# A change to a kernel

A Trainium2 kernel in Tile. Each change is traced through the code before it is run; then its result is given, and at the end why.

## The inputs

From the reference program:

~~~python
D_MODEL = 2048
BATCH = 1
SEQ = 128
DEPTH = 2
DEC_BATCH = 1
DEC_SEQ = 128
PAST_LEN = 128
GRID_W = 64
H_RET = 8
DK_RET = 128
DV_RET = 128
D_RET = H_RET * DV_RET
H_ATT = 8
H_KV = 2
G_ATT = H_ATT // H_KV
DH_ATT = 128
D_ATT = H_ATT * DH_ATT
D_MIX = D_RET + D_ATT
D_IN = 2 * H_RET * DK_RET + 2 * H_RET * DV_RET + H_ATT * DH_ATT + 2 * H_KV * DH_ATT
WINDOW = 128
BLOCK = 128
D_FF = 5632
CONV_W = 3
N_MOD = 6
ROPE_BASE = 10000.0
EPS = 1e-6
NEG_INF = -1e30
kernel_name = "hybrid_retention_swa_prefix_dit_step"
_drawn_inputs = setup_inputs
def setup_inputs(seed: int = 0) -> dict:
    key = jax.random.key(seed)
    ks = jax.random.split(key, 20)
    f32 = jnp.float32
    nrm = lambda k, shape, s: jax.random.normal(k, shape, f32) * s
    base_decay = jnp.log1p(-(2.0 ** (-5.0 - jnp.arange(H_RET, dtype=f32))))
    return {
        "x_prompt": nrm(ks[0], (BATCH, SEQ, D_MODEL), 1.0),
        "x_sample": nrm(ks[1], (DEC_BATCH, DEC_SEQ, D_MODEL), 1.0),
        "cache_k": nrm(ks[2], (DEC_BATCH, DEPTH, H_KV, PAST_LEN, DH_ATT), 1.0),
        "cache_v": nrm(ks[3], (DEC_BATCH, DEPTH, H_KV, PAST_LEN, DH_ATT), 1.0),
        "state_ret": nrm(ks[4], (DEC_BATCH, DEPTH, 2, H_RET, DK_RET, DV_RET), 0.1),
        "c": nrm(ks[5], (DEC_BATCH, D_MODEL), 1.0),
        "c_ctx": nrm(ks[6], (D_MODEL,), 1.0),
        "w_mod": nrm(ks[7], (DEPTH, D_MODEL, N_MOD * D_MODEL), 0.5 * D_MODEL ** -0.5),
        "b_mod": nrm(ks[8], (DEPTH, N_MOD * D_MODEL), 0.02),
        "w_in": nrm(ks[9], (DEPTH, D_MODEL, D_IN), D_MODEL ** -0.5),
        "w_out": nrm(ks[10], (DEPTH, D_MIX, D_MODEL), D_MIX ** -0.5),
        "ret_log_decay": base_decay * (1.0 + nrm(ks[11], (DEPTH, 2, H_RET), 0.05)),
        "ret_gn": 1.0 + nrm(ks[12], (DEPTH, D_RET), 0.02),
        "att_sink": nrm(ks[13], (DEPTH, H_ATT), 0.5),
        "w_up": nrm(ks[14], (DEPTH, D_MODEL, 2 * D_FF), D_MODEL ** -0.5),
        "conv_w": nrm(ks[15], (DEPTH, CONV_W, 2 * D_FF), CONV_W ** -0.5),
        "conv_b": nrm(ks[16], (DEPTH, 2 * D_FF), 0.02),
        "w_down": nrm(ks[17], (DEPTH, D_FF, D_MODEL), D_FF ** -0.5),
        "final_gain": 1.0 + nrm(ks[18], (D_MODEL,), 0.02),
    }
def setup_inputs(seed=0):
    import zlib
    import numpy as np
    out = dict(_drawn_inputs(seed))
    spreads = {}
    factors = {'cache_k': 2.903,
     'state_ret': 2.98,
     'ret_gn': 8.0,
     'att_sink': 8.0,
     'conv_b': 7.386,
     'final_gain': 2.843}
    for name, (base, spread) in spreads.items():
        noise = np.random.default_rng([zlib.crc32(name.encode()), seed]).standard_normal(out[name].shape)
        drawn = base * np.exp(spread * noise) if base else spread * noise
        out[name] = __import__('jax').numpy.asarray(drawn.astype(out[name].dtype))
    for name, factor in factors.items():
        out[name] = (out[name] * factor).astype(out[name].dtype)
    return out
~~~

## The kernel

This version passes the check below.

~~~python
from collections import deque
from contextlib import ExitStack
import concourse.bass as bass
import concourse.tile as tile
from concourse import mybir
from concourse._compat import with_exitstack
F32 = mybir.dt.float32
F32R = mybir.dt.float32r
BF16 = mybir.dt.bfloat16
AF = mybir.ActivationFunctionType
ALU = mybir.AluOpType
AX = mybir.AxisListType
P = 128
D = 2048
KC = D // P
DEPTH = 2
NH = 8
FF = 5632
FC = FF // P
EPS = 1e-6
SCALE = 128 ** -0.5
PIECE = 8
UNIT = 8
MUNIT = 16
LOOK = 3
RAWB = 5
MODB = 3
THIRDS = ((0, 16), (16, 16), (32, 12))
_C = {}
_n = 0
for _name, _w in (("ident", 128), ("bmod", DEPTH * 96), ("perm", 128), ("cos", 128), ("sin", 128), ("diff", 128),
                  ("idx", 4), ("convw", DEPTH * 3 * 2 * FC),
                  ("convb", DEPTH * 2 * FC), ("gn", DEPTH * NH), ("gain", KC), ("sink", DEPTH * NH),
                  ("lgd", DEPTH * 2 * NH)):
    _C[_name] = (_n, _w)
    _n += _w
NCST = _n
WIDE = 8
WNAME = {"kv": "w_in", "q": "w_in", "ret": "w_in", "out": "w_out", "up": "w_up", "down": "w_down"}
def build_work():
    groups, items = [], []
    def add(kind, l, ns, kcs, **kw):
        groups.append(dict(kind=kind, l=l, ns=ns, kcs=kcs, key=f"{WNAME[kind]}{l}", parts=1, **kw))
        return len(groups) - 1
    def item(gi, kcs, part=0, major=0):
        order = [(i, kc) for kc in kcs[:major] for i in range(4)]
        order += [(i, kc) for i in range(4) for kc in kcs[major:]]
        items.append(dict(g=gi, order=order, part=part))
    def duo(ga, gb):
        order = [(i, kc) for kc in full[:12] for i in range(8)]
        order += [(i + k, kc) for i in range(0, 8, 2) for k in range(2) for kc in full[12:]]
        items.append(dict(g=ga, gb=gb, order=order, part=0))
    full = list(range(KC))
    mix = list(range(8, 16)) + list(range(8))
    for l in range(DEPTH):
        heads = [add("kv", l, [40, 41, 42, 43], full)]
        heads += [add("q", l, [32 + 4 * g + i for i in range(4)], full, g=g) for g in range(2)]
        heads += [add("ret", l, [h, 8 + h, 16 + h, 24 + h], full, h=h) for h in range(NH)]
        if l == 0:
            for q in range(3):
                for gi in heads[:WIDE]:
                    groups[gi]["parts"] = 4
                    item(gi, full[4 * q:4 * q + 4], q)
            for i in (0, 1, 2, 8, 3, 4, 9, 5, 6, 7, 10):
                item(heads[i], full[12:] if i < WIDE else full, 3 if i < WIDE else 0)
        else:
            duo(heads[0], heads[1])
            for gi in heads[2:]:
                item(gi, full)
        for j in range(4):
            item(add("out", l, [4 * j + i for i in range(4)], mix), mix, major=12 if j == 0 else 0)
        for t, (c0, nc_) in enumerate(THIRDS):
            for c in range(c0, c0 + nc_, 2):
                gi = add("up", l, [c, FC + c, c + 1, FC + c + 1], full, c=c, c0=c0)
                if c == 2:
                    duo(gi - 1, gi)
                elif c > 2:
                    item(gi, full)
            kcs = list(range(nc_))
            for j in range(4):
                gi = add("down", l, [4 * j + i for i in range(4)], kcs, c0=c0, last=t == len(THIRDS) - 1)
                item(gi, kcs, major=nc_ - 4 if j == 0 else 0)
    pieces, units, length = [], [], {}
    for it in items:
        g = groups[it["g"]]
        key = g["key"]
        for a in range(0, len(it["order"]), PIECE):
            if not units or units[-1]["key"] != key or units[-1]["n"] == UNIT:
                if units:
                    pieces[-1]["lastp"] = True
                units.append(dict(key=key, n=0, off=length.get(key, 0), tiles=[]))
            u = units[-1]
            tiles = it["order"][a:a + PIECE]
            pieces.append(dict(u=len(units) - 1, a=u["n"], it=it, first=a == 0, tiles=tiles, lastp=False))
            base = g.get("c0", 0) if g["kind"] == "down" else 0
            ns = g["ns"] + (groups[it["gb"]]["ns"] if "gb" in it else [])
            u["tiles"] += [(base + kc, ns[n]) for n, kc in tiles]
            u["n"] += PIECE
            length[key] = length.get(key, 0) + PIECE
    pieces[-1]["lastp"] = True
    return groups, items, pieces, units, length
MU = KC * KC // MUNIT
PESEQ = [(0, 2), (0, 3)]
QSTART = [(0, 1 - i // 2, b) for b in range(4) for i in (0, 2)]
QMID = [(1, 2, 1), (1, 2, 2), (1, 2, 3)]
QNORM = {("up", 0): (0, 5, 0), ("kv", 1): (1, 2, 0), ("up", 1): (1, 5, 0)}
QSEQ = QSTART + QMID + list(QNORM.values())
DVESEQ = [(l, v, u) for l, v, n in ((0, 4, 0), (0, 5, 4), (1, 1, 0), (1, 0, 0), (1, 4, 0), (1, 3, 0), (1, 5, 4))
          for u in range(n, KC)]
DSHARE = {"kv": 0.38, "q": 0.38, "ret": 0.38, "out": 0.42, "up": 0.36, "down": 0.42}
@with_exitstack
def body(ctx: ExitStack, tc: tile.TileContext, io):
    nc = tc.nc
    groups, items, pieces, units, _ = build_work()
    events = []
    mods = [("mod", (l, v, u)) for l, v in PESEQ for u in range(MU)]
    mods += [("modq", (*q, h)) for q in QMID for h in range(MU // 4)]
    dots = [(*d, k) for d in DVESEQ for k in range(2)]
    issued = [0, 0]
    gstart = {}
    for j, p in enumerate(pieces):
        g = groups[p["it"]["g"]]
        gstart.setdefault((g["kind"], g["l"]), j)
        g.setdefault("first", j)
    def mod_event():
        if issued[0] < len(mods):
            events.append(mods[issued[0]])
            issued[0] += 1
    def dot_event():
        if issued[1] < len(dots):
            l, v, u, k = dots[issued[1]]
            events.append(("dot", (l, v, u, k)))
            if (u, k) == (KC - 1, 1):
                events.append(("dend", (l, v)))
            issued[1] += 1
    ahead = 3 * 2 * WIDE
    knots = [(ahead - 5, 0), (gstart["out", 0], 3 * MU // 2), (gstart["up", 0] - 6, 2 * MU), (gstart["kv", 1] + 16, 2 * MU),
             (gstart["out", 1] - 2, 11 * MU // 4)]
    def quota(j, knots):
        if j <= knots[0][0]:
            return 0
        for (a, x), (b, y) in zip(knots, knots[1:]):
            if j <= b:
                return x + (y - x) * (j - a) // (b - a)
        return knots[-1][1]
    first_use = {0: "kv", 1: "kv", 2: "out", 3: "up", 4: "up", 5: "down"}
    due = [gstart[first_use[v], l] - 6 for l, v, u, k in dots]
    room = [0.0] * len(pieces)
    for j, p in enumerate(pieces):
        g = groups[p["it"]["g"]]
        ends = any(gstart[k] - 6 < j <= gstart[k] + 12 for k in QNORM)
        if not ends:
            if j >= gstart["out", 0]:
                room[j] = DSHARE[g["kind"]]
            elif j >= ahead or j >= 2 * WIDE and j % (2 * WIDE) >= 11:
                room[j] = 0.3
    plan, credit, nd = [0] * len(pieces), 0.0, 0
    for j in range(len(pieces)):
        while nd < len(dots) and due[nd] <= j:
            plan[j], nd = plan[j] + 1, nd + 1
        rate = max([sum(x <= d for x in due[nd:]) / max(sum(room[j:d]), 0.1) for d in sorted(set(due[nd:]))], default=0)
        credit = min(credit + room[j] * rate, 2.0)
        if room[j] and nd < len(dots) and (nd % 2 or credit >= 1):
            plan[j], credit, nd = 1, credit - 1, nd + 1
        if j + 1 < len(pieces) and room[j] and not room[j + 1] and nd % 2:
            plan[j], nd = plan[j] + 1, nd + 1
    def startup(b, i):
        for h in range(MU // 8):
            events.append(("modq", (0, 1 - i // 2, b, MU // 8 * (i % 2) + h)))
    for i in range(4):
        startup(0, i)
        if i == 1:
            events.append(("norm1", None))
        if i == 2:
            events.append(("norm2", None))
    events.append(("hu", (0, 0, range(0, 4))))
    events.append(("fin", None))
    events.append(("presplit", 1))
    events.append(("h", (0, 0, range(0, 4))))
    events.append(("presplit", LOOK))
    events.append(("tables", 0))
    nq = 2 * WIDE
    for j, p in enumerate(pieces):
        g = groups[p["it"]["g"]]
        kind, l = g["kind"], g["l"]
        if "gb" in p["it"] and p["first"]:
            w = 0 if kind == "kv" else 1
            start = j
            q = QNORM[kind, l]
            events.append(("modq", (*q, 1)))
            events.append(("norm1", None))
            for h in range(2, 4):
                events.append(("modq", (*q, h)))
            events.append(("norm2", None))
            for k in range(2):
                events.append(("h", (l, w, range(k, k + 1))))
            chunks = deque(range(2, KC))
        for (k, n), q in QNORM.items():
            if j == gstart[k, n] - 4:
                events.append(("modq", (*q, 0)))
        hs = []
        if "gb" in p["it"]:
            if (j - start) % 3 != 2:
                for _ in range(2):
                    if chunks:
                        hs.append(chunks.popleft())
            if hs:
                hs = (l, w, hs)
        events.append(("piece", (j, hs)))
        if j < 3 * nq:
            q, i = divmod(j, nq)
            if i in (0, 4, 7, 10):
                startup(q + 1, (0, 4, 7, 10).index(i))
            if i == 11:
                events.append(("fin", None))
            if i in (11, 13):
                events.append(("h2", (0, 0, 4 * q + i - 7)))
        if j >= ahead - 5 and not hs and issued[0] + 1 < quota(j, knots):
            mod_event()
            mod_event()
        for _ in range(plan[j]):
            dot_event()
    events.append(("norm1", None))
    events.append(("norm2", None))
    loads = {"main": [("main", i) for i in range(len(units))], "mod": []}
    def need(key):
        if key not in loads["mod"]:
            loads["mod"].append(key)
    for ev, arg in events:
        if ev in ("mod", "modq"):
            need((ev, arg))
        elif ev == "dot":
            need(("dot", arg[:3]))
    one = ctx.enter_context(tc.tile_pool(name="one", bufs=1))
    wp = ctx.enter_context(tc.tile_pool(name="wp", bufs=RAWB))
    vp = ctx.enter_context(tc.tile_pool(name="vp", bufs=MODB))
    sp_ = ctx.enter_context(tc.tile_pool(name="split", bufs=LOOK + 1))
    gp = ctx.enter_context(tc.tile_pool(name="grp", bufs=11))
    tp = ctx.enter_context(tc.tile_pool(name="tmp", bufs=1))
    ps_m = ctx.enter_context(tc.tile_pool(name="ps_m", bufs=5, space=bass.MemoryType.PSUM))
    ps_x = ctx.enter_context(tc.tile_pool(name="ps_x", bufs=2, space=bass.MemoryType.PSUM))
    ps_d = ctx.enter_context(tc.tile_pool(name="ps_d", bufs=1, space=bass.MemoryType.PSUM))
    cst = one.tile([P, NCST], F32, name="cst")
    xT = one.tile([P, KC, 256], F32, name="xT")
    hT = one.tile([P, KC, 512], F32R, name="hT")
    sc = one.tile([P, 2 * KC + 30], F32, name="sc")
    ones = one.tile([P, P], F32, name="ones")
    mean = one.tile([P, 1], F32, name="mean")
    mhalf = one.tile([P, 2], F32, name="mhalf")
    acc = one.tile([P, 2, D], F32, name="cbc")
    hua = one.tile([P, 4, 256], F32, name="hua")
    ssq = one.tile([P, 256], F32, name="ssq")
    rb = one.tile([P, 256], F32, name="rb")
    KT = one.tile([P, 2, 3, P], F32, name="KT")
    vtok = one.tile([P, 3, 2, P], F32, name="vtok")
    Dt = one.tile([P, NH, P], F32, name="Dt")
    dec = one.tile([P, 4, NH], F32, name="dec")
    def C(name, lo=0, n=None):
        o, w = _C[name]
        n = w - lo if n is None else n
        return cst[:, o + lo:o + lo + n]
    ident = C("ident")
    def aux():
        return ps_x.tile([P, 512], F32, tag="x", name="aux")
    modT = {}
    raw, nload, held = {}, {"main": 0, "mod": 0}, {"main": 0, "mod": 0}
    def pump():
        while nload["mod"] < len(loads["mod"]) and held["mod"] < MODB:
            key = loads["mod"][nload["mod"]]
            t = vp.tile([P, MUNIT * P], F32, tag="vec", name="vec")
            src = io["w_" + key[0]]
            if key[0] == "dot":
                at = (DVESEQ.index(key[1]),)
            else:
                at = ((PESEQ if key[0] == "mod" else QSEQ).index(key[1][:-1]), key[1][-1])
            for i in at:
                src = src[i]
            nc.sync.dma_start(t, src)
            raw[key] = t
            nload["mod"] += 1
            held["mod"] += 1
        while nload["main"] < len(units) and held["main"] < RAWB and nload["mod"] >= MU // 2:
            i = nload["main"]
            u = units[i]
            n = u["n"] * P
            t = wp.tile([P, UNIT * P], F32, tag="raw", name="raw")
            src = io[u["key"]][u["off"] * P * P:(u["off"] + u["n"]) * P * P]
            nc.sync.dma_start(t[:, :n], src.rearrange("(p f) -> p f", p=P))
            raw["main", i] = t
            nload["main"] += 1
            held["main"] += 1
    def done(key):
        held["main" if key[0] == "main" else "mod"] -= 1
        del raw[key]
        pump()
    md = [None]
    for l in range(DEPTH):
        modT[l] = one.tile([P, 6, KC, 2], F32, tag="modT", name="modT", bufs=2)
    def new_mod():
        md[0] = ps_d.tile([P, 512], F32, name="md")
    def close_mod(ps, l, v, b=None):
        mod_fin()
        ev = tp.tile([P, 512], F32, tag="t2", name="mev", bufs=4)
        nc.scalar.copy(ev, ps)
        def fin(ps):
            if b is None:
                dst = modT[l][:, v, :, :]
                bias = C("bmod", l * 96 + v * KC, KC).rearrange("p (j c) -> p c j", j=4)
                nc.vector.tensor_tensor(dst.rearrange("p (j c) s -> p c j s", j=4),
                                        ps.rearrange("p (c j s) -> p c j s", c=4, j=4)[:, :, :, 0:2],
                                        bias.unsqueeze(3).to_broadcast([P, 4, 4, 2]), op=ALU.add)
            else:
                dst = modT[l][:, v, 4 * b:4 * b + 4, :]
                nc.vector.tensor_reduce(dst, ps.rearrange("p (c j s) -> p c s j", c=4, j=4)[:, :, 0:2, :], axis=AX.X,
                                        op=ALU.add)
                bias = C("bmod", l * 96 + v * KC + 4 * b, 4)
                nc.vector.tensor_tensor(dst, dst, bias.unsqueeze(2).to_broadcast([P, 4, 2]), op=ALU.add)
            if v in (1, 4):
                nc.vector.tensor_scalar_add(dst, dst, 1.0)
        pend.append((fin, ev))
    def emit_modq(l, v, b, h):
        key = ("modq", (l, v, b, h))
        t = raw[key]
        if h == 0:
            new_mod()
        nk = 4 * KC // MU
        for i in range(nk):
            kc = nk * h + i
            j = kc % 4
            nc.tensor.matmul(md[0][32 * j:32 * j + 32, :], sc[:, 2 * kc:2 * kc + 32], t[:, 512 * i:512 * i + 512],
                             start=kc < 4, stop=kc >= 12)
        done(key)
        if h == MU // 4 - 1:
            close_mod(md[0], l, v, b)
    def emit_mod(l, v, u):
        key = ("mod", (l, v, u))
        t = raw[key]
        if u == 0:
            new_mod()
        for j in range(4):
            nc.tensor.matmul(md[0][32 * j:32 * j + 32, :], sc[:, 2 * u:2 * u + 32], t[:, 512 * j:512 * j + 512],
                             start=u == 0, stop=u == MU - 1)
        done(key)
        if u == MU - 1:
            close_mod(md[0], l, v)
    def emit_dot(l, v, u, k):
        key = ("dot", (l, v, u))
        nc.vector.scalar_tensor_tensor(hua.rearrange("p c t -> p (c t)").bitcast(BF16), raw[key], 1.0, acc[:, k, :],
                                       op0=ALU.mult, op1=ALU.mult, accum_out=modT[l][:, v, u, k:k + 1])
        if k == 1:
            done(key)
    def end_dots(l, v):
        u = min(d[2] for d in DVESEQ if d[:2] == (l, v))
        dst = modT[l][:, v, u:, :]
        bias = C("bmod", l * 96 + v * KC + u, KC - u)
        nc.vector.tensor_tensor(dst, dst, bias.unsqueeze(2).to_broadcast([P, KC - u, 2]), op=ALU.add)
        if v in (1, 4):
            nc.vector.tensor_scalar_add(dst, dst, 1.0)
    def cond_task():
        nc.scalar.dma_start(acc, io["cb"])
        for _ in range(4):
            yield
        for k in range(2):
            for i in range(2):
                c = acc[:, k, 1024 * i:1024 * i + 1024]
                nc.scalar.activation(c, c, AF.Silu)
            yield
    pend = []
    def mod_fin():
        if not pend:
            return
        fin, ev = pend.pop()
        ps = aux()
        for i in range(4):
            nc.tensor.transpose(ps[:, P * i:P * i + P], ev[:, P * i:P * i + P], ident)
        fin(ps)
    side = deque()
    def step_side():
        mod_fin()
        while side:
            t = side[0]
            if len(side) > 1 and t[1] and side[1][1] and t[2] > side[1][2] + 3:
                t = side[1]
            try:
                next(t[0])
                t[2] += 1
                return
            except StopIteration:
                side.remove(t)
    def add_side(task, twin=False):
        side.append([task, twin, 0])
    hi_t, lo_t = {}, {}
    nsplit = [0]
    def split_upto(n):
        while nsplit[0] < min(n, len(pieces)):
            j = nsplit[0]
            p = pieces[j]
            key = ("main", p["u"])
            r = raw[key][:, p["a"] * P:(p["a"] + PIECE) * P]
            hi = sp_.tile([P, PIECE * P], F32R, tag="hi", name="hi")
            lo = sp_.tile([P, PIECE * P], F32R, tag="lo", name="lo")
            nc.scalar.copy(hi, r)
            nc.vector.tensor_tensor(lo, r, hi.bitcast(F32), op=ALU.subtract)
            hi_t[j], lo_t[j] = hi, lo
            if p["lastp"]:
                done(key)
            nsplit[0] += 1
    def square(kc):
        x = xT[:, kc, :]
        if kc == 0:
            nc.scalar.activation(ssq, x, AF.Square)
        else:
            t = tp.tile([P, 256], F32, tag="t1", name="sq", bufs=3)
            nc.scalar.activation(t, x, AF.Square)
            if kc == KC - 1:
                diag[0] = t
            else:
                nc.vector.tensor_tensor(ssq, ssq, t, op=ALU.add)
    def chunks(t):
        return t.rearrange("p s (k t) -> p (s k) t", t=256)
    def square_out(kc):
        square(kc)
        nc.scalar.activation(chunks(acc)[:, kc, :], xT[:, kc, :], AF.Copy, scale=C("gain", kc, 1))
    def once(f, *args):
        f(*args)
        yield
    diag = [None]
    def norm1():
        ps = aux()
        for s in range(2):
            for t in (ssq, diag[0]):
                nc.tensor.matmul(ps[:, s:s + 1], t[:, P * s:P * s + P], mean, start=t is ssq, stop=t is not ssq)
        ms = tp.tile([P, 2], F32, tag="ms", name="ms")
        nc.vector.tensor_scalar_add(ms, ps[:, 0:2], EPS)
        rs = tp.tile([P, 2], F32, tag="rs", name="rs")
        nc.gpsimd.tensor_tensor(rs, ms, mhalf, op=ALU.pow)
        dg = tp.tile([P, 256], F32, tag="t1", name="dg", bufs=3)
        nc.vector.tensor_scalar_mul(dg[:, 0:P], ident, rs[:, 0:1])
        nc.scalar.activation(dg[:, P:256], ident, AF.Copy, scale=rs[:, 1:2])
        diag[0] = dg
    def norm2():
        ps = aux()
        nc.tensor.matmul(ps[:, 0:256], ones, diag[0], start=True, stop=True)
        nc.scalar.copy(rb, ps[:, 0:256])
        return ps
    hu = {}
    def emit_hu(l, w, kcs, ahead=True):
        m = modT[l]
        for kc in kcs:
            if ahead:
                u = hua[:, kc % 4, :]
            else:
                u = tp.tile([P, 256], F32, tag="t1", name="hu", bufs=3)
            hu[kc] = u
            for s in range(2):
                a = slice(P * s, P * s + P)
                nc.vector.scalar_tensor_tensor(u[:, a], xT[:, kc, a], m[:, 3 * w + 1, kc, s:s + 1], rb[:, a],
                                               op0=ALU.mult, op1=ALU.mult)
    def emit_h2(l, w, kc, between=lambda: None):
        m = modT[l]
        t = tp.tile([P, 2, 256], F32, tag="t2", name="ht", bufs=4)
        nc.vector.tensor_tensor(t, xT[:, kc:kc + 2, :], rb.unsqueeze(1).to_broadcast([P, 2, 256]), op=ALU.mult)
        between()
        for i in range(2):
            for s in range(2):
                a = slice(P * s, P * s + P)
                nc.scalar.activation(t[:, i, a], t[:, i, a], AF.Identity, bias=m[:, 3 * w, kc + i, s:s + 1],
                                     scale=m[:, 3 * w + 1, kc + i, s:s + 1])
        hi = hT[:, kc:kc + 2, 0:256]
        nc.scalar.copy(hi, t)
        nc.vector.tensor_tensor(hT[:, kc:kc + 2, 256:512], t, hi.bitcast(F32), op=ALU.subtract)
    def emit_h(l, w, kcs, between=None):
        m = modT[l]
        emit_hu(l, w, [kc for kc in kcs if kc not in hu], ahead=False)
        us = [hu.pop(kc) for kc in kcs]
        if between:
            between()
        for kc, u in zip(kcs, us):
            for s in range(2):
                a = slice(P * s, P * s + P)
                sh = m[:, 3 * w, kc, s:s + 1]
                nc.scalar.activation(hT[:, kc, a], u[:, a], AF.Identity, bias=sh)
        for kc, u in zip(kcs, us):
            for s in range(2):
                a = slice(P * s, P * s + P)
                sh = m[:, 3 * w, kc, s:s + 1]
                nc.vector.scalar_tensor_tensor(hT[:, kc, 256 + P * s:384 + P * s], u[:, a], sh,
                                               hT[:, kc, a].bitcast(F32), op0=ALU.add, op1=ALU.subtract)
    cur = {}
    def emit_piece(j):
        p = pieces[j]
        it = p["it"]
        gi = it["g"]
        g = groups[gi]
        if g["parts"] > 1:
            wide_piece(j, p, gi, g)
            return
        if "gb" in it:
            duo_piece(j, p, it)
            return
        if p["first"]:
            cur.clear()
            cur["ps"] = [None] * 4
            cur["n"] = [0] * 4
        nk = len(it["order"]) // 4
        fin = []
        c = cur["n"]
        for i, (n, kc) in enumerate(p["tiles"]):
            single = g["ns"][n] >= KC - 2 and last_add(g)
            if halves(j, g):
                src = Y(kc) if g["kind"] == "down" else hT[:, kc, :]
                if cur["ps"][n] is None:
                    cur["ps"][n] = ps_m.tile([P, 512], F32, tag="m", name="acc")
                out = cur["ps"][n]
                c[n] += 1
                nc.tensor.matmul(out, hi_t[j][:, P * i:P * i + P], src, start=c[n] == 1, stop=False,
                                 skip_group_check=True)
                nc.tensor.matmul(out[:, 0:256], lo_t[j][:, P * i:P * i + P], src[:, 0:256], start=False,
                                 stop=c[n] == nk, skip_group_check=True)
                if c[n] == nk:
                    fin.append((n, out, single))
                continue
            b = n if single else n // 2 * 2
            if cur["ps"][b] is None:
                cur["ps"][b] = ps_m.tile([P, 512], F32, tag="m", name="acc")
            out = cur["ps"][b][:, 256 * (n - b):256 * (n - b) + 256]
            c[n] += 1
            src = Y(kc) if g["kind"] in ("out", "down") else hT[:, kc, :]
            triple(out, j, i, src, c[n] == 1 and n == b, c[n] == nk)
            if c[n] == nk and (single or n % 2 == 1):
                fin.append((n, cur["ps"][b], single))
            if i == PIECE // 2 - 1 and len(side) > 1:
                step_side()
        del hi_t[j], lo_t[j]
        for n, ps, single in fin:
            if halves(j, g):
                if n % 2 == 0:
                    cur["r"] = tp.tile([P, 512], F32, tag="t2", name="r", bufs=4)
                r = cur["r"][:, 256 * (n % 2):256 * (n % 2) + 256]
                t = tp.tile([P, 256], F32, tag="t1", name="tb", bufs=3)
                nc.scalar.copy(t, ps[:, 256:512])
                nc.vector.tensor_tensor(r, ps[:, 0:256], t, op=ALU.add)
                if single:
                    evac_one(g, g["ns"][n], r)
                elif n % 2 == 1:
                    evac(gi, g, n, cur["r"])
            elif single:
                evac_one(g, g["ns"][n], ps)
            else:
                evac(gi, g, n, ps)
        run_later()
    def wide_piece(j, p, gi, g):
        n0, part = p["tiles"][0][0], p["it"]["part"]
        ps = ps_m.tile([P, 512], F32, tag="m", name="acc")
        for i, (n, kc) in enumerate(p["tiles"]):
            out = ps[:, 256 * (n - n0):256 * (n - n0) + 256]
            k = kc % 4
            triple(out, j, i, hT[:, kc, :], k == 0, k == 3)
            if i == PIECE // 2 - 1 and len(side) > 1:
                step_side()
        del hi_t[j], lo_t[j]
        if part == 0:
            if n0 == 0:
                grp[gi] = gp.tile([P, 4, 256], F32, tag="g4", name="grp")
            nc.scalar.copy(grp[gi][:, n0:n0 + 2, :], ps.rearrange("p (n t) -> p n t", n=2))
        else:
            r = grp[gi][:, n0:n0 + 2, :]
            nc.vector.tensor_tensor(r, ps.rearrange("p (n t) -> p n t", n=2), r, op=ALU.add)
        if part == g["parts"] - 1 and n0 == 2:
            start_task(gi, g)
    def triple(out, j, i, src, first, last):
        hi, lo = (t[j][:, P * i:P * i + P] for t in (hi_t, lo_t))
        nc.tensor.matmul(out, hi, src[:, 0:256], start=first, stop=False, skip_group_check=True)
        nc.tensor.matmul(out, hi, src[:, 256:512], start=False, stop=False, skip_group_check=True)
        nc.tensor.matmul(out, lo, src[:, 0:256], start=False, stop=last, skip_group_check=True)
    def duo_piece(j, p, it):
        if p["first"]:
            cur.clear()
            cur["ps"] = [ps_m.tile([P, 512], F32, tag="m", name="acc") for _ in range(4)]
        for i, (n, kc) in enumerate(p["tiles"]):
            out = cur["ps"][n // 2][:, 256 * (n % 2):256 * (n % 2) + 256]
            triple(out, j, i, hT[:, kc, :], kc == 0 and n % 2 == 0, kc == KC - 1)
        del hi_t[j], lo_t[j]
        n, kc = p["tiles"][-1]
        if kc == KC - 1:
            gi = it["gb"] if n >= 4 else it["g"]
            evac(gi, groups[gi], n % 4, cur["ps"][n // 2])
        run_later()
    def start_task(gi, g):
        kind, l, r = g["kind"], g["l"], grp.pop(gi)
        if kind == "kv":
            add_side(kv_task(l, r))
        elif kind == "q":
            add_side(q_task(l, g["g"], r))
        elif kind == "ret":
            add_side(ret_task(l, g["h"], r), True)
    ytile = {}
    def Y(kc, new=False):
        if new and kc // 2 not in ytile:
            ytile[kc // 2] = gp.tile([P, 2, 512], F32R, tag="g4", name="ypair")
        return ytile[kc // 2][:, kc % 2, :]
    grp = {}
    later, fresh = [], []
    def run_later():
        for t in list(later):
            if next(t, None) is None:
                later.remove(t)
        later.extend(fresh)
        fresh.clear()
    def halves(j, g):
        return g["l"] == DEPTH - 1 and g["kind"] in ("up", "down") and g["first"] >= gstart["down", DEPTH - 1]
    def last_add(g):
        return g["kind"] == "out" or g["kind"] == "down" and g["last"]
    def evac_one(g, nt, ps):
        l, v = g["l"], 2 if g["kind"] == "out" else 5
        for s in range(2):
            a = slice(P * s, P * s + P)
            nc.vector.scalar_tensor_tensor(xT[:, nt, a], ps[:, a], modT[l][:, v, nt, s:s + 1], xT[:, nt, a],
                                           op0=ALU.mult, op1=ALU.add)
        fresh.append(once(square_out if g["kind"] == "down" and l == DEPTH - 1 else square, nt))
        if nt == KC - 1:
            ytile.clear()
    def evac(gi, g, n, ps):
        kind, l = g["kind"], g["l"]
        pv = ps.rearrange("p (n t) -> p n t", n=2)
        if kind == "up":
            c = g["c"] + n // 2
            fresh.append(ffn_pair(l, pv, c, c - g["c0"]))
        elif kind in ("kv", "q", "ret"):
            if n == 1:
                grp[gi] = gp.tile([P, 4, 256], F32, tag="g4", name="grp")
            nc.scalar.copy(grp[gi][:, n - 1:n + 1, :], pv)
            if n == 3:
                start_task(gi, g)
        else:
            nt = g["ns"][n - 1]
            v = 2 if kind == "out" else 5
            t = tp.tile([P, 512], F32, tag="t2", name="gx", bufs=4)
            tv = t.rearrange("p (n t) -> p n t", n=2)
            for i in range(2):
                for s in range(2):
                    nc.scalar.activation(tv[:, i, P * s:P * s + P], pv[:, i, P * s:P * s + P], AF.Copy,
                                         scale=modT[l][:, v, nt + i, s:s + 1])
            nc.vector.tensor_tensor(xT[:, nt:nt + 2, :], tv, xT[:, nt:nt + 2, :], op=ALU.add)
            for i in range(2):
                if last_add(g):
                    fresh.append(once(square_out if kind == "down" and l == DEPTH - 1 else square, nt + i))
            if nt + 1 == KC - 1:
                ytile.clear()
            if nt == 0 and kind == "down" and g["last"] and l + 1 < DEPTH:
                add_side(layer_tables(l + 1))
    def ffn_pair(l, pv, c, ca):
        o = []
        cv = tp.tile([P, 2, 2, P], F32, tag="t2", name="cv", bufs=4)
        for k in range(2):
            f = c + k * FC
            src = pv[:, k, :].rearrange("p (s t) -> p s t", s=2)
            t = cv[:, k, :, :]
            w = C("convw", (l * 3 + 1) * 2 * FC + f, 1)
            nc.scalar.activation(t, src, AF.Identity, bias=C("convb", l * 2 * FC + f, 1), scale=w)
        yield True
        for k in range(2):
            f = c + k * FC
            src = pv[:, k, :].rearrange("p (s t) -> p s t", s=2)
            t = cv[:, k, :, :]
            w = [C("convw", (l * 3 + j) * 2 * FC + f, 1) for j in range(3)]
            nc.vector.scalar_tensor_tensor(t[:, :, 1:P], src[:, :, 0:P - 1], w[0], t[:, :, 1:P],
                                           op0=ALU.mult, op1=ALU.add)
            nc.vector.scalar_tensor_tensor(t[:, :, 0:P - 1], src[:, :, 1:P], w[2], t[:, :, 0:P - 1],
                                           op0=ALU.mult, op1=ALU.add)
            o.append(t.rearrange("p s t -> p (s t)"))
        yield True
        nc.scalar.activation(o[0], o[0], AF.Silu)
        nc.vector.tensor_tensor(o[1], o[0], o[1], op=ALU.mult)
        yield True
        split_act(ca, o[1])
    def split_act(kc, src):
        y = Y(kc, True)
        nc.scalar.copy(y[:, 0:256], src)
        nc.vector.tensor_tensor(y[:, 256:512], src, y[:, 0:256].bitcast(F32), op=ALU.subtract)
    def layer_tables(l):
        for d in range(2):
            lg = C("lgd", (2 * l + d) * NH, NH)
            nc.vector.tensor_scalar_mul(dec[:, d, :], lg, C("idx", d, 1))
            nc.vector.tensor_scalar_mul(dec[:, 2 + d, :], lg, C("idx", 2 + d, 1))
        nc.scalar.activation(dec, dec, AF.Exp)
        nc.vector.tensor_scalar_mul(dec[:, 2:4, :], dec[:, 2:4, :], SCALE)
        yield
        for h in range(NH):
            t = tp.tile([P, 256], F32, tag="t1", name="dtmp", bufs=3)[:, 0:P]
            nc.vector.tensor_scalar(Dt[:, h, :], C("diff"), 0.0, C("lgd", 2 * l * NH + h, 1), op0=ALU.max,
                                    op1=ALU.mult)
            nc.vector.tensor_scalar(t, C("diff"), 0.0, C("lgd", (2 * l + 1) * NH + h, 1), op0=ALU.min,
                                    op1=ALU.mult)
            nc.vector.tensor_tensor(Dt[:, h, :], Dt[:, h, :], t, op=ALU.subtract)
            yield
        nc.scalar.activation(Dt, Dt, AF.Exp)
        nc.vector.tensor_tensor(Dt, Dt, ident.unsqueeze(1).to_broadcast([P, NH, P]), op=ALU.add)
        yield
    def rope(dst, src, n):
        ps = aux()
        v = ps[:, 0:n * P].rearrange("p (n t) -> p n t", n=n)
        nc.tensor.matmul(v, C("perm"), src, start=True, stop=True)
        t = tp.tile([P, 4, P], F32, tag="t2", name="rt", bufs=4)[:, 0:n, :]
        nc.vector.tensor_tensor(t, v, C("sin").unsqueeze(1).to_broadcast([P, n, P]), op=ALU.mult)
        nc.vector.tensor_tensor(dst, src, C("cos").unsqueeze(1).to_broadcast([P, n, P]), op=ALU.mult)
        nc.vector.tensor_tensor(dst, dst, t, op=ALU.add)
    def kv_task(l, r):
        nc.scalar.dma_start(KT[:, :, 2, :], io["cache_kT"][l])
        nc.scalar.dma_start(vtok[:, 2, :, :], io["cache_v"][l])
        yield
        nc.scalar.dma_start(io["new_kT"][l], r[:, 0:2, 0:P])
        nc.scalar.dma_start(io["new_vT"][l], r[:, 2:4, 0:P])
        rope(KT[:, :, 1, :], r[:, 0:2, P:256], 2)
        nc.scalar.copy(KT[:, :, 0, :], r[:, 0:2, 0:P])
        ps = aux()
        for s in range(2):
            for k in range(2):
                nc.tensor.transpose(ps[:, (2 * s + k) * P:(2 * s + k + 1) * P], r[:, 2 + k, P * s:P * s + P], ident)
        nc.scalar.copy(vtok[:, 0:2, :, :], ps.rearrange("p (s k d) -> p s k d", s=2, k=2))
        yield
    def q_task(l, g, r):
        yield
        rope(r[:, :, P:256], r[:, :, P:256], 4)
        yield
        batches = ((0, range(4)), (1, range(2)), (1, range(2, 4)))
        prs = {}
        def scores(j):
            s, heads = batches[j]
            nh = len(heads)
            nb = 4 // nh
            ps = aux()
            for i, h in enumerate(heads):
                rhs = KT[:, g, 0, :] if s == 0 else KT[:, g, 1:3, :]
                nc.tensor.matmul(ps[:, i * nb * P:(i + 1) * nb * P], r[:, h, P * s:P * s + P], rhs,
                                 start=True, stop=True)
            sv = ps.rearrange("p (h k) -> p h k", h=nh)
            st = tp.tile([P, 5, 4], F32, tag="st", name="st", bufs=2)
            mx, es, sm, rc, nm = (st[:, i, 0:nh] for i in range(5))
            sink = C("sink", l * NH + 4 * g + heads[0], nh)
            nc.vector.tensor_reduce(mx, sv, axis=AX.X, op=ALU.max)
            nc.vector.scalar_tensor_tensor(mx, mx, SCALE, sink, op0=ALU.mult, op1=ALU.max)
            nc.vector.tensor_tensor(es, sink, mx, op=ALU.subtract)
            nc.vector.tensor_scalar_mul(nm, mx, -1.0)
            pr = tp.tile([P, 512], F32, tag="t2", name="pr", bufs=4)
            pv = pr.rearrange("p (h k) -> p h k", h=nh)
            nc.scalar.activation(es, es, AF.Exp)
            for i in range(nh):
                nc.scalar.activation(pv[:, i, :], sv[:, i, :], AF.Exp, bias=nm[:, i:i + 1], scale=SCALE,
                                     accum_out=sm[:, i:i + 1])
            prs[j] = pr, pv, sm, es, rc, nh, nb
        def norm(j):
            pr, pv, sm, es, rc, nh, nb = prs[j]
            nc.vector.tensor_tensor(sm, sm, es, op=ALU.add)
            nc.vector.reciprocal(rc, sm)
            nc.vector.tensor_tensor(pv, pv, rc.unsqueeze(2).to_broadcast([P, nh, nb * P]), op=ALU.mult)
            prs[j] = pr
        def flip(j):
            pr = prs.pop(j)
            ps = aux()
            for i in range(4):
                nc.tensor.transpose(ps[:, P * i:P * i + P], pr[:, P * i:P * i + P], ident)
            pt = tp.tile([P, 512], F32, tag="t2", name="pt", bufs=4)
            nc.scalar.copy(pt, ps)
            prs[j, "t"] = pt
        def mix(j):
            s, heads = batches[j]
            nh = len(heads)
            nb = 4 // nh
            ps = aux()
            o = ps[:, 0:nh * P].rearrange("p (h t) -> p h t", h=nh)
            ptv = prs.pop((j, "t")).rearrange("p (h b t) -> p h b t", h=nh, b=nb)
            for b in range(nb):
                nc.tensor.matmul(o, vtok[:, s + b, g, :], ptv[:, :, b, :], start=b == 0, stop=b == nb - 1)
            for i in range(0, nh, 2):
                c = 8 + 4 * g + heads[i]
                Y(c, True)
                yt = ytile[c // 2]
                hi = yt[:, :, P * s:P * s + P]
                nc.scalar.copy(hi, o[:, i:i + 2, :])
                nc.vector.tensor_tensor(yt[:, :, 256 + P * s:384 + P * s], o[:, i:i + 2, :], hi.bitcast(F32),
                                        op=ALU.subtract)
        for step in ([(scores, 0)], [(scores, 1)], [(norm, 0)], [(norm, 1)], [(flip, 0)], [(scores, 2), (mix, 0)],
                     [(flip, 1), (norm, 2)], [(mix, 1)], [(flip, 2)], [(mix, 2)]):
            for f, j in step:
                f(j)
            yield
    s0 = {}
    horder = []
    for it in items:
        g = groups[it["g"]]
        if g["kind"] == "ret" and it["part"] == g["parts"] - 1:
            horder.append((g["l"], g["h"]))
    def load_s0(i):
        if i >= len(horder):
            return
        l, h = horder[i]
        s0[l, h] = gp.tile([P, 2, P], F32, tag="s0", name="s0", bufs=2)
        nc.scalar.dma_start(s0[l, h], io["state"][l, h])
    def ret_task(l, h, r):
        yield
        q, k, v = (r[:, i, :] for i in range(3))
        ps = aux()
        for s in range(2):
            a = slice(P * s, P * s + P)
            nc.tensor.matmul(ps[:, a], k[:, a], q[:, a], start=True, stop=True)
            nc.tensor.transpose(ps[:, 256 + P * s:384 + P * s], v[:, a], ident)
        ra = tp.tile([P, 4, P], F32, tag="t2", name="ra", bufs=4)
        st, vt = ra[:, 0:2, :], ra[:, 2:4, :]
        nc.vector.scalar_tensor_tensor(st, ps[:, 0:256].rearrange("p (s t) -> p s t", s=2), SCALE,
                                       Dt[:, h, :].unsqueeze(1).to_broadcast([P, 2, P]), op0=ALU.mult, op1=ALU.mult)
        nc.scalar.copy(vt, ps[:, 256:512].rearrange("p (s t) -> p s t", s=2))
        ps2 = aux()
        nc.tensor.transpose(ps2[:, 0:P], k[:, 0:P], ident)
        rk = tp.tile([P, 4, P], F32, tag="t2", name="rk", bufs=4)
        kt, vd = rk[:, 0, :], rk[:, 1:3, :]
        nc.scalar.copy(kt, ps2[:, 0:P])
        nc.scalar.activation(r[:, 3, :], r[:, 3, :], AF.Silu)
        yield
        for d in range(2):
            nc.vector.tensor_scalar_mul(vd[:, d, :], vt[:, 0, :], dec[:, 2 + d, h:h + 1])
        ps = aux()
        for s in range(2):
            nc.tensor.matmul(ps[:, P * s:P * s + P], st[:, s, :], vt[:, s, :], start=True, stop=True)
        nc.tensor.matmul(ps[:, 256:512], q[:, P:256], s0[l, h], start=True, stop=True)
        ro = tp.tile([P, 4, P], F32, tag="t2", name="ro", bufs=4)
        o, kv = ro[:, 0:2, :], ro[:, 2:4, :]
        load_s0(horder.index((l, h)) + 2)
        nc.scalar.copy(o, ps[:, 0:256].rearrange("p (s t) -> p s t", s=2))
        for d in range(2):
            nc.vector.scalar_tensor_tensor(o[:, 1, :], ps[:, 256 + P * d:384 + P * d], dec[:, d, h:h + 1], o[:, 1, :],
                                           op0=ALU.mult, op1=ALU.add)
        yield
        ps = aux()
        nc.tensor.matmul(ps[:, 0:256], kt, vd, start=True, stop=True)
        nc.scalar.copy(kv, ps[:, 0:256].rearrange("p (s t) -> p s t", s=2))
        nc.scalar.dma_start(io["new_state"][l, h], kv)
        bs = tp.tile([P, 2, 6], F32, tag="bs", name="bs")
        ag = tp.tile([P, 2, 2], F32, tag="ag", name="ag")
        rs = tp.tile([P, 2], F32, tag="grs", name="grs")
        for s in range(2):
            nc.vector.bn_stats(bs[:, s, :], o[:, s, :])
        for s in range(2):
            nc.vector.bn_aggr(ag[:, s, :], bs[:, s, :])
        nc.vector.tensor_scalar_add(rs, ag[:, :, 1], EPS)
        nc.gpsimd.tensor_tensor(rs, rs, mhalf, op=ALU.pow)
        yield
        for s in range(2):
            nc.vector.tensor_scalar(o[:, s, :], o[:, s, :], ag[:, s, 0:1], rs[:, s:s + 1], op0=ALU.subtract,
                                    op1=ALU.mult)
        yield
        ps = aux()
        for s in range(2):
            nc.tensor.transpose(ps[:, P * s:P * s + P], o[:, s, :], ident)
        yf = tp.tile([P, 256], F32, tag="t1", name="ry", bufs=3)
        nc.vector.scalar_tensor_tensor(yf, ps[:, 0:256], C("gn", l * NH + h, 1), r[:, 3, :], op0=ALU.mult,
                                       op1=ALU.mult)
        split_act(h, yf)
        yield
    with tc.manual_schedule():
        nc.gpsimd.memset(sc, 0.0)
        nc.sync.dma_start(sc[:, 0:2 * KC], io["cc"])
        pump()
        early = _C["perm"][0]
        nc.scalar.dma_start(cst[:, :early], io["cst"][:, :early])
        for i in range(2):
            nc.scalar.dma_start(xT[:, 8 * i:8 * i + 8, :], io["xT"][:, 8 * i:8 * i + 8, :])
        nc.gpsimd.memset(ones, 1.0)
        nc.gpsimd.memset(mean, 1.0 / D)
        nc.gpsimd.memset(mhalf, -0.5)
        nc.scalar.activation(sc[:, 0:2 * KC], sc[:, 0:2 * KC], AF.Silu)
        for kc in range(KC):
            square(kc)
        for ev, arg in events:
            if ev == "mod":
                emit_mod(*arg)
            elif ev == "dot":
                emit_dot(*arg)
            elif ev == "dend":
                end_dots(*arg)
            elif ev == "modq":
                emit_modq(*arg)
            elif ev == "presplit":
                split_upto(arg)
            elif ev == "fin":
                mod_fin()
            elif ev == "norm1":
                while later or fresh:
                    run_later()
                norm1()
                mod_fin()
            elif ev == "norm2":
                norm2()
            elif ev == "tables":
                nc.scalar.dma_start(cst[:, early:], io["cst"][:, early:])
                load_s0(0)
                load_s0(1)
                add_side(layer_tables(arg))
                add_side(cond_task())
            elif ev == "hu":
                emit_hu(*arg)
            elif ev == "h2":
                emit_h2(*arg)
            elif ev == "h":
                emit_h(*arg)
            else:
                j, hs = arg
                if hs:
                    emit_h2(hs[0], hs[1], hs[2][0], lambda: split_upto(j + LOOK + 1))
                else:
                    split_upto(j + LOOK + 1)
                emit_piece(j)
                step_side()
        for i, (a, b) in enumerate(((0, 1), (1, 4), (4, 8), (8, 12), (12, 16))):
            nc.vector.tensor_tensor(xT[:, a:b, :], chunks(acc)[:, a:b, :],
                                    rb.unsqueeze(1).to_broadcast([P, b - a, 256]), op=ALU.mult)
            (nc.sync, nc.scalar)[i % 2].dma_start(io["yT"][:, a:b, :], xT[:, a:b, :])
def layout(inputs):
    import numpy as np
    a = {k: np.asarray(v) for k, v in inputs.items()}
    f = np.float32
    arrays = {}
    groups, _, _, units, length = build_work()
    for key, n in length.items():
        arrays[key] = np.empty(n * P * P, f)
    tiled = {}
    for u in units:
        key = u["key"]
        if key not in tiled:
            w = a[key[:-1]][int(key[-1])]
            tiled[key] = w.reshape(w.shape[0] // P, P, w.shape[1] // P, P)
        t = tiled[key][[k for k, _ in u["tiles"]], :, [n for _, n in u["tiles"]], :]
        arrays[key][u["off"] * P * P:(u["off"] + u["n"]) * P * P] = t.transpose(1, 0, 2).reshape(-1)
    wm = a["w_mod"].reshape(DEPTH, MU // 4, 4 * KC // MU, P, 6, 4, 512)
    arrays["w_modq"] = np.stack([wm[l, :, :, :, v, b].transpose(0, 2, 1, 3).reshape(MU // 4, P, MUNIT * P) for l, v, b in QSEQ])
    wm = a["w_mod"].reshape(DEPTH, MU, KC // MU, P, 6, D)
    arrays["w_mod"] = np.stack([wm[l, :, :, :, v].transpose(0, 2, 1, 3).reshape(MU, P, MUNIT * P) for l, v in PESEQ])
    wm = a["w_mod"].reshape(DEPTH, D, 6, KC, P)
    arrays["w_dot"] = np.stack([wm[l, :, v, u].T for l, v, u in DVESEQ])
    arrays["cb"] = np.ascontiguousarray(np.broadcast_to(np.stack([a["c_ctx"].reshape(D), a["c"].reshape(D)]), (P, 2, D)))
    xp = a["x_prompt"].reshape(P, KC, P).transpose(2, 1, 0)
    xs = a["x_sample"].reshape(P, KC, P).transpose(2, 1, 0)
    arrays["xT"] = np.ascontiguousarray(np.concatenate([xp, xs], axis=2))
    arrays["cache_kT"] = np.ascontiguousarray(a["cache_k"][0].transpose(0, 3, 1, 2))
    arrays["cache_v"] = np.ascontiguousarray(a["cache_v"][0].transpose(0, 2, 1, 3))
    arrays["state"] = np.ascontiguousarray(a["state_ret"][0].transpose(0, 2, 3, 1, 4))
    cst = np.zeros((P, NCST), f)
    def put(name, v):
        o, w = _C[name]
        cst[:, o:o + w] = np.asarray(v, f).reshape(P, w)
    i = np.arange(P)
    put("ident", np.eye(P))
    j = i % 64
    perm = np.zeros((P, P))
    low = j < 32
    perm[i[low] + 32, i[low]] = -1.0
    perm[i[~low] - 32, i[~low]] = 1.0
    put("perm", perm)
    inv = f(10000.0) ** (-np.arange(32, dtype=f) / f(32))
    ang_r = (i // 64).astype(f)[:, None] * inv
    ang_c = (i % 64).astype(f)[:, None] * inv
    ang = np.concatenate([ang_r, ang_r, ang_c, ang_c], axis=1)
    put("cos", np.cos(ang).T)
    put("sin", np.sin(ang).T)
    put("diff", i[None, :] - i[:, None])
    put("idx", np.stack([i + 1, P - i, P - 1 - i, i], axis=1))
    put("bmod", a["b_mod"].reshape(DEPTH * 96, P).T)
    put("convw", a["conv_w"].reshape(-1, P).T)
    put("convb", a["conv_b"].reshape(-1, P).T)
    put("gn", a["ret_gn"].reshape(-1, P).T)
    put("gain", a["final_gain"].reshape(-1, P).T)
    put("sink", np.broadcast_to(a["att_sink"].reshape(-1), (P, DEPTH * NH)))
    put("lgd", np.broadcast_to(a["ret_log_decay"].reshape(-1), (P, DEPTH * 2 * NH)))
    arrays["cst"] = cst
    cc = np.stack([a["c_ctx"].reshape(KC, P).T, a["c"].reshape(KC, P).T], axis=2)
    arrays["cc"] = np.ascontiguousarray(cc.reshape(P, 2 * KC))
    return arrays
OUTS = {
    "yT": (P, KC, 256),
    "new_kT": (DEPTH, P, 2, P),
    "new_vT": (DEPTH, P, 2, P),
    "new_state": (DEPTH, NH, P, 2, P),
}
def kernel(**inputs):
    import numpy as np
    import concourse.bacc as bacc
    from concourse.bass_utils import run_bass_kernel_spmd
    nc = bacc.Bacc("TRN2", target_bir_lowering=False, num_devices=1, dynamic_dma_scratch_size=1024)
    arrays = {f"in_{k}": v for k, v in layout(inputs).items()}
    io = {}
    for k, v in arrays.items():
        io[k[3:]] = nc.dram_tensor(k, v.shape, mybir.dt.from_np(v.dtype), kind="ExternalInput").ap()
    for k, s in OUTS.items():
        io[k] = nc.dram_tensor(f"out_{k}", s, F32, kind="ExternalOutput").ap()
    with tile.TileContext(nc) as tc:
        body(tc, io)
    r = run_bass_kernel_spmd(nc, [arrays], core_ids=[0])
    res = {k: np.asarray(r.results[0][f"out_{k}"]) for k in OUTS}
    y = res["yT"].transpose(2, 1, 0).reshape(256, D)
    nk = res["new_kT"].transpose(0, 2, 3, 1)[None]
    nv = res["new_vT"].transpose(0, 2, 3, 1)[None]
    ns = res["new_state"].transpose(0, 3, 1, 2, 4)[None]
    out = (y[None, :P], y[None, P:], nk, nv, ns)
    return tuple(np.ascontiguousarray(o) for o in out)
~~~

## The check

Each version is built for the chip and then run in the instruction-level simulator with its race detector on. The run must end, and the outputs must be finite and agree with the reference within bounds. A version can fail by a data race, a semaphore race, a deadlock, NaN or inf, wrong values, a read of memory that it has not written, or a refusal by the build. The simulator fills memory that was never written with NaN and refuses most reads of bytes that still belong to an earlier tile. Tile gives a tile its slot at its first write; tiles of one tag take their slots in the order in which the code first writes them, while other ready work may be reordered; a deadlock over slots is found when the kernel is built. The race detector takes semaphore waits and drains, with what follows from them, as order. Queue order serves between TensorE's matmuls and transposes, except in the row-tile case below; on another engine it does not order a compute instruction's write after an earlier compute instruction's read, whatever the distance. It also counts as data races, when nothing orders them, two engines on one PSUM bank and 32-partition quadrant, reads included; two matmuls from different row tiles of one tiling mode into one bank and quadrant; and two Pool instructions in which different Q7 cores both read or both write the same 16 partitions, the cores being counted from each operand's start partition. A wait on an engine's compute instruction covers its earlier compute instructions. Most reads of SBUF or PSUM bytes last written under another tensor's name are refused, padding included.

## Change 1, to the kernel above

~~~diff
--- before.py
+++ after.py
@@ -237,8 +237,8 @@
     sp_ = ctx.enter_context(tc.tile_pool(name="split", bufs=LOOK + 1))
     gp = ctx.enter_context(tc.tile_pool(name="grp", bufs=11))
     tp = ctx.enter_context(tc.tile_pool(name="tmp", bufs=1))
-    ps_m = ctx.enter_context(tc.tile_pool(name="ps_m", bufs=5, space=bass.MemoryType.PSUM))
-    ps_x = ctx.enter_context(tc.tile_pool(name="ps_x", bufs=2, space=bass.MemoryType.PSUM))
+    ps_m = ctx.enter_context(tc.tile_pool(name="ps_m", bufs=4, space=bass.MemoryType.PSUM))
+    ps_x = ctx.enter_context(tc.tile_pool(name="ps_x", bufs=3, space=bass.MemoryType.PSUM))
     ps_d = ctx.enter_context(tc.tile_pool(name="ps_d", bufs=1, space=bass.MemoryType.PSUM))
     cst = one.tile([P, NCST], F32, name="cst")
     xT = one.tile([P, KC, 256], F32, name="xT")
@@ -375,8 +375,14 @@
             nc.tensor.transpose(ps[:, P * i:P * i + P], ev[:, P * i:P * i + P], ident)
         fin(ps)
     side = deque()
-    def step_side():
+    def step_side(middle=False):
         mod_fin()
+        twins = len(side) > 1 and side[0][1] and side[1][1]
+        if not (middle and twins):
+            one_stage()
+            if twins:
+                one_stage()
+    def one_stage():
         while side:
             t = side[0]
             if len(side) > 1 and t[1] and side[1][1] and t[2] > side[1][2] + 3:
@@ -530,7 +536,7 @@
             if c[n] == nk and (single or n % 2 == 1):
                 fin.append((n, cur["ps"][b], single))
             if i == PIECE // 2 - 1 and len(side) > 1:
-                step_side()
+                step_side(True)
         del hi_t[j], lo_t[j]
         for n, ps, single in fin:
             if halves(j, g):
@@ -557,7 +563,7 @@
             k = kc % 4
             triple(out, j, i, hT[:, kc, :], k == 0, k == 3)
             if i == PIECE // 2 - 1 and len(side) > 1:
-                step_side()
+                step_side(True)
         del hi_t[j], lo_t[j]
         if part == 0:
             if n0 == 0:
@@ -585,6 +591,9 @@
         if kc == KC - 1:
             gi = it["gb"] if n >= 4 else it["g"]
             evac(gi, groups[gi], n % 4, cur["ps"][n // 2])
+            if groups[gi]["kind"] == "up":
+                for _ in range(2):
+                    next(fresh[-1])
         run_later()
     def start_task(gi, g):
         kind, l, r = g["kind"], g["l"], grp.pop(gi)
~~~

### Trace

1. Hunks in order.
   - Pools: `ps_m` goes from `bufs=5` to 4 and `ps_x` from 2 to 3. `ps_d` stays at 1.
   - `step_side(middle=False)`: it calls `mod_fin()`, then no stage, one stage or two, depending on `middle` and `twins`. The old loop body becomes `one_stage`.
   - `emit_piece` and `wide_piece`: the mid-piece call becomes `step_side(True)`.
   - `duo_piece`: after an "up" `evac`, `next(fresh[-1])` is called twice.

2. PSUM space. A [P,512] F32 tile is 2048 bytes per partition, one bank. 4+3+1 = 8 banks, as 5+2+1 was. This closes.

3. Duo hunk. `evac` of kind "up" appends `ffn_pair(...)` to `fresh`, so `fresh[-1]` is that generator. The first `next` issues the ACT activations from `pv` and reaches `yield True`. The second issues the DVE reads of `src` and reaches the second `yield True`. `run_later` then moves the generator to `later`. Two more calls do the Silu with its product, and then `split_act`. All four parts still run once and in order. In a kv duo, `groups[gi]["kind"]` is "kv" or "q", so the test skips it. The last `next(t, None)` returns None and removes the generator. This closes.

4. Does the earlier `split_act` take a "g4" slot too soon? The out phase holds 8 pair tiles, and `ytile.clear()` runs at its last evacuation, before the up duo. The pool has 11 slots, and the last reads of the old tiles are matmuls written earlier. This closes.

5. Twin stages. `one_stage` keeps the choice `t[2] > side[1][2] + 3`; the stages' spacing from the pieces changes. Does this overfill tag "t2" (4 slots)? A ret task takes `ra` and `rk` in one stage and `ro` in the next. `ra` has its last read in the stage that makes `ro`, and `rk` in the stage after. The other task starts only once the first is four stages ahead, by which time only `ro` of the first is live: 1+2, then 1+3 at most, as before. `mev` is consumed by `mod_fin()` before any stage. The tile in `emit_h2` is used locally, although `split_upto` stands between its uses, and that takes no t2 tile. This closes.

6. State tiles "s0" (2 slots): `load_s0(horder.index((l, h)) + 2)` comes after the matmul that reads `s0[l, h]`, and the ret tasks reach that stage in list order. The third `ps_x` slot adds no holder, because every `aux()` tile is read within the same stage. This closes.

7. `ps_m` with 4 slots, which tiles are live together? These kinds are taken in turn.
   - `wide_piece`: one tile, evacuated at once.
   - Duo: 4 tiles at `first`. The item before the kv duo is a layer 0 down, whose `evac` reads PSUM at once. The item before the up duo is out, also read at once. Exactly 4 are live.
   - After the up duo, item c=4 needs one tile. Pair 0 was read in piece 12 of the duo. This is free.
   - Ordinary up item: n=0,1 share a tile over pieces 0-3, and n=2,3 share one over pieces 4-7. The first tile's deferred reads fall in pieces 4 and 5, so 2 are live.
   - Out and non-half down: 2 pair tiles, or one pair and two singles in the item of columns 12-15. A deferred up tile adds 1, giving 3 at the first down item.

8. The `halves` branch gives every n its own tile: `if cur["ps"][n] is None: cur["ps"][n] = ps_m.tile(...)`. It applies when `g["first"] >= gstart["down", DEPTH - 1]`, and equality holds for the first layer 1 down item (c0=0, j=0). That item has `major=nc_ - 4` = 12, so its order is `[(i, kc) for kc in kcs[:major] for i in range(4)]`. With `PIECE = 8`, piece 0 is (0..3, kc 0), (0..3, kc 1). Four new tiles get their first writes at i=0,1,2,3 of that one piece.

9. What is still held there? The item before is up, l=1, c=14. Its first piece is below `gstart["down", 1]`, so it is not a half item. Call its last piece m: n=3, kc 8..15, `c[n] == nk` = 16, and `fin` holds (3, pair tile of n=2,3). `evac` only does `fresh.append(ffn_pair(...))`. `run_later()` in piece m loops over `later` first and then extends it with `fresh`, so none of this generator runs in piece m. The eager calls of the change sit only in `duo_piece`, and this item goes through `emit_piece`.

10. Reads of that pair tile: stage one (ACT) at `run_later()` after the matmuls of piece m+1, and stage two (DVE, `src[:, :, 0:P - 1]` and `src[:, :, 1:P]`) at the end of piece m+2. Piece m+1 is piece 0 of the down item. Live: 1 pair tile + 4 new = 5. The earlier pool had exactly 5; now it has 4. The new tile for n=3, written at i=3, must take the slot of the pair tile, which is free only after the DVE reads in m+2. No `norm1` event falls between m and m+1 to drain `later`.

11. Can the DVE reach those reads while TensorE waits? Event m+2 begins with `split_upto(j + LOOK + 1)`, which splits piece m+5 before `emit_piece(m+2)`. Tags "hi" and "lo" have `LOOK + 1` = 4 slots. Pieces m+1..m+4 hold them, so the split of m+5 needs the slots of m+1. Those are released when the matmuls of m+1 are done, and these include the one at i=3 and all after it. On DVE, `nc.vector.tensor_tensor(lo, r, hi.bitcast(F32), ...)` for m+5 is written ahead of the ffn stage two. The Trainium skill's TensorE page, "TensorE: Matmul & The Clock Gate", says ACT and DVE queues are strict FIFO and that matmuls stay in program order; only LDWEIGHTS is pulled ahead. The loop closes:
   - matmul i=3 of m+1 waits for DVE stage two;
   - stage two stands behind the lo split of m+5;
   - that split waits for the matmuls of m+1.

12. Could the scheduler lift stage two above the split? The body stands under `with tc.manual_schedule():`, so by its name the written order is kept; its inside is not printed. If ready work were hoisted, stage one and stage two depend only on finished matmuls and the t2 tile `cv`, and the cycle could be avoided. That is the remaining doubt.

13. Later places, briefly. In half up items and half down items, `fin` copies PSUM into `r` in the same piece, so the two later down majors start with nothing deferred in PSUM and hold 4 tiles. Only the transition of step 9 exceeds the pool.

14. Weighing. The stage doubling, the duo calls and the bank total close. The transition from up c=14 to the first half down item of layer 1 needs five accumulators in four slots, with the releasing reads written behind work that needs the blocked matmuls. The forecast is a deadlock over slots, found at build time, before any value is computed.

Verdict before the run: it deadlocks (chance of passing: 7 in 100).

### Result

The version deadlocked.

~~~text
DeadlockException: Deadlock detected!
Tile acc_21309 (needed by I-21310, InstMatmult from kernel.py::522) is waiting for a slot of tag 'm' of pool 'ps_m' (bufs=4); all of that tag's slots are held by acc_21167, acc_21300, acc_21303, acc_21306.
Tile hi_21323 (needed by I-21325, InstTensorCopy from kernel.py::408) is waiting for a slot of tag 'hi' (without tag= or offset=, a tile's tag is its name) of pool 'split' (bufs=4); all of that tag's slots are held by hi_21195, hi_21229, hi_21261, hi_21294.
Tile raw_21327 (needed by I-21328, InstDMACopy from kernel.py::288) is waiting for a slot of tag 'raw' (without tag= or offset=, a tile's tag is its name) of pool 'wp' (bufs=5); all of that tag's slots are held by raw_21165, raw_21199, raw_21233, raw_21265, raw_21298.
If the tiles on a line above must be live at the same time, raise bufs= for their tag or give some of them another tag.
  line 1004, in kernel: with tile.TileContext(nc) as tc:
~~~

## Trying a fix

Steps 9 to 11 found this. `acc_21309` is the fourth new accumulator of the first layer 1 down piece; `acc_21167`, likely the up c=14 pair tile, still holds a slot. `hi_21323` is the blocked split. The pair tile's reads must come before that piece.

~~~diff
--- before.py
+++ after.py
@@ -555,4 +555,7 @@
             else:
                 evac(gi, g, n, ps)
+        if j + 1 == gstart["down", DEPTH - 1]:
+            for _ in range(2):
+                next(fresh[-1])
         run_later()
     def wide_piece(j, p, gi, g):
~~~

Both stages that read the last up pair now stand at the end of piece m, before the split of m+5, so four slots serve four new accumulators. The generator's remaining two stages keep their order. At most two `cv` tiles then share the four `t2` slots. Later major items follow half items whose PSUM is copied in the same piece. The remaining risk is an error elsewhere that the deadlock hid, chiefly in the respaced twin stages. Chance of passing: 88 in 100.

The patched version passed the check.

The pass confirms that four `ps_m` slots are enough once the last up pair is read at the end of its own piece; the patched version was not run on a chip. The patch cures the fault and keeps the 4/3/1 split of PSUM, the twin stages and the duo calls. What it gives up, at this one switch, is the deferral of the pair's two reading stages into the next pieces. The two later layer 1 down items with `major` follow half items, and the layer 0 ones open two pair tiles beside one deferred tile, so the code shows no further place to mend.

## Why change 1 failed

A tile needs a free slot at its first write, and reads that would free one are no help when the written order is kept, as under `manual_schedule()`, and they are written on the same engine behind a split that itself needs the blocked piece to finish. The rule comes from the message and the code. The passing kernel writes these lines in the same order; its fifth `ps_m` slot exactly covered the four new accumulators and the deferred pair tile.

On a chip. The build stops while the instructions are being ordered, so no program exists and nothing reaches a chip.

The trace in hindsight. Steps 8 to 11 decided it. The message also shows the `hi` wait that step 11 derived, and the patched version, which moves the two reading stages at the switch of step 9, passes with four slots. That also bears out the rest of step 14: the pool sizes, the stage doubling and the duo calls pass together.

Step 5 is off in "1+2, then 1+3 at most". With `t[2] > side[1][2] + 3` the order is first task stage 5, second task stage 2, first task stage 6, second task stage 3. The first task's `ro` has its last read in stage 6, so the second count is 0+3, and the peak is 3. Its closing still holds.

Step 12 rested on the unprinted inside of `manual_schedule()`. The deadlock settles that doubt: the releasing reads were not lifted past the split.

To carry over. When a change takes a slot away from a tag, count at each switch between kinds of work the new tiles first written before the deferred reads of the old ones, plus those old tiles. If the sum exceeds the slots, check whether the releasing reads stand behind work that itself waits for the blocked write, such as the look-ahead split here.
